# A change to a kernel

A Trainium2 kernel in raw Bass. Each change is traced through the code before it is run; then its result is given, and at the end why.

## The inputs

From the reference program:

~~~python
D_MODEL = 1024
BATCH = 1
SEQ = 512
DEPTH = 2
N_EVEN = (DEPTH + 1) // 2
N_ODD = DEPTH // 2
DN_ALPHA = (2 * DEPTH) ** 0.25
DN_BETA = (8 * DEPTH) ** -0.25
LN_EPS = 1e-5
RWKV_WIDTH = D_MODEL // 2
RWKV_HEAD_DIM = 64
RWKV_HEADS = RWKV_WIDTH // RWKV_HEAD_DIM
W_LORA = 64
A_LORA = 64
G_LORA = 128
RWKV_GN_EPS = 64e-5
RWKV_COLS = 3 * RWKV_WIDTH + W_LORA + A_LORA + G_LORA
RWKV_SPLITS = [RWKV_WIDTH, 2 * RWKV_WIDTH, 3 * RWKV_WIDTH, 3 * RWKV_WIDTH + W_LORA, 3 * RWKV_WIDTH + W_LORA + A_LORA]
LRU_WIDTH = D_MODEL // 2
LRU_BLOCKS = 8
LRU_BLOCK = LRU_WIDTH // LRU_BLOCKS
LRU_C = 8.0
LRU_CONV = 4
EVEN_IN = RWKV_COLS + 2 * LRU_WIDTH
EVEN_MIX = RWKV_WIDTH + LRU_WIDTH
CONF_WIDTH = D_MODEL // 2
CONF_CONV = 31
SSM_INNER = D_MODEL
SSM_HEAD_DIM = 64
SSM_HEADS = SSM_INNER // SSM_HEAD_DIM
SSM_GROUPS = 2
SSM_HEADS_PER_GROUP = SSM_HEADS // SSM_GROUPS
SSM_STATE = 128
SSM_CONV = 4
SSM_CHUNK = 128
SSM_XBC = SSM_INNER + 2 * SSM_GROUPS * SSM_STATE
N_MEM = 256
~~~

The reference program's inputs, by name, type and shape:

~~~text
x: float32 [1, 512, 1024]
mem: float32 [1, 256, 1024]
ev_w_in: float32 [1, 1024, 2816]
ev_mu: float32 [1, 1792]
ev_w0: float32 [1, 512]
ev_w2: float32 [1, 64, 512]
ev_a0: float32 [1, 512]
ev_a2: float32 [1, 64, 512]
ev_g2: float32 [1, 128, 512]
ev_k_k: float32 [1, 512]
ev_k_a: float32 [1, 512]
ev_r_k: float32 [1, 8, 64]
ev_gn_g: float32 [1, 512]
ev_gn_b: float32 [1, 512]
ev_lru_conv_w: float32 [1, 4, 512]
ev_lru_conv_b: float32 [1, 512]
ev_lru_wa: float32 [1, 8, 64, 64]
ev_lru_ba: float32 [1, 512]
ev_lru_wx: float32 [1, 8, 64, 64]
ev_lru_bx: float32 [1, 512]
ev_lru_lam: float32 [1, 512]
ev_w_out: float32 [1, 1024, 1024]
od_w_in: float32 [1, 1024, 3600]
od_cf_conv_w: float32 [1, 31, 512]
od_cf_conv_b: float32 [1, 512]
od_cf_ln_g: float32 [1, 512]
od_cf_ln_b: float32 [1, 512]
od_ssm_conv_w: float32 [1, 4, 1536]
od_ssm_conv_b: float32 [1, 1536]
od_dt_bias: float32 [1, 16]
od_a_log: float32 [1, 16]
od_d_skip: float32 [1, 16]
od_ssm_norm_g: float32 [1, 1024]
od_w_out: float32 [1, 1536, 1024]
xa_wq: float32 [2, 1024, 1024]
xa_wk: float32 [2, 1024, 1024]
xa_wv: float32 [2, 1024, 1024]
xa_wo: float32 [2, 1024, 1024]
ffn_w1: float32 [2, 1024, 4096]
ffn_w2: float32 [2, 4096, 1024]
ln_mix_g: float32 [2, 1024]
ln_mix_b: float32 [2, 1024]
ln_mem_g: float32 [2, 1024]
ln_mem_b: float32 [2, 1024]
ln_ffn_g: float32 [2, 1024]
ln_ffn_b: float32 [2, 1024]
~~~

## The kernel

This version passes the check below. Parts that the changes do not touch are left out, as marked.

~~~python
from collections import deque
from contextlib import ExitStack
import concourse.bass as bass
from concourse import mybir
F32 = mybir.dt.float32
F32R = mybir.dt.float32r
ALU = mybir.AluOpType
ACT = mybir.ActivationFunctionType
AX_X = mybir.AxisListType.X
P = 128
T = 512
D = 1024
KD = D // P
NT = T // P
MEM = 256
HALF = 512
CHUNK = 1024
W_SLOTS = 3
PAD = 4
PW = PAD + T
ALPHA = 4.0 ** 0.25
LN_EPS = 1e-5
GN_EPS = 64e-5
HEADS_XA = 4
D_FF = 4096
QUARTERS = 4
RC = 64
NRC = T // RC
RD = 64
SC = 128
NSC = T // SC
CONF_TAPS = 31
POOL_TAPS = 14
DVE_TAPS = CONF_TAPS - POOL_TAPS - 1
CP = 32
VARIANCE_ADDED = 5
ROWS_BY_POOL = {2: 2, 4: 7, 6: 10}
SQUARES_ADDED = {1: 8, 2: 11, 3: 12, 5: 13, 6: 14}
RUN_IN = 20
NEG_EXP_HALF = -0.6065306597126334
ORDER0 = [12, 13, 0, 1, 4, 5, 8, 9, 2, 3, 6, 7, 10, 11, 14, 15, 16, 17, 18, 19, 20, 21]
IN0 = [("in0_0", 2), ("in0_1", 4), ("in0_2", 4), ("in0_3", 2), ("in0_4", 2), ("in0_5", 2), ("in0_6", 2), ("in0_7", 4)]
PLACE0 = [(_name, _i) for _name, _count in IN0 for _i in range(_count)]
PLACE1 = [(("cgate", "cval")[_i % 2], _i // 2) for _i in range(8)] + [("dtin", 0)] + [("xbc", _i) for _i in range(12)] + \
    [("zin", _i) for _i in range(8)]
STREAM = []
for _l in range(2):
    STREAM += IN0 if _l == 0 else [("in1", 29)]
    STREAM += [(f"out{_l}", 8 if _l == 0 else 12),
               (f"k{_l}", 8), (f"v{_l}", 8), (f"q{_l}", 8), (f"wo{_l}", 8)]
    for _q in range(QUARTERS):
        STREAM += [(f"up{_l}_{_q}", 8), (f"down{_l}_{_q}", 8)]
FIRST = {}
_n = 0
for _name, _count in STREAM:
    FIRST[_name] = _n
    _n += _count
N_CHUNKS = _n
SOURCE = list(range(N_CHUNKS))
SOURCE[FIRST["in1"]:FIRST["in1"] + 8] = [FIRST["in1"] + _i for _i in (4, 0, 5, 1, 6, 2, 7, 3)]
VEC_TILES = [("mu", 14), ("w0", 4), ("a0", 4), ("kk", 4), ("ka", 4), ("rk", 4), ("gng", 4), ("gnb", 4),
             ("lcw", 16), ("lcb", 4), ("lba", 4), ("lbx", 4), ("lam", 4),
             ("ccw", CONF_TAPS * 4), ("ccb", 4), ("clg", 4), ("clb", 4),
             ("scw", 48), ("scb", 12), ("sng", 8), ("dsk", 8), ("lng", 48), ("lnb", 48), ("dtb", 1), ("alog", 1)]
VEC = {}
_n = 0
for _name, _count in VEC_TILES:
    VEC[_name] = _n
    _n += _count
N_VEC = _n
TILES = []
for _l in range(2):
    if _l == 0:
        TILES += [IN0[0], IN0[1], ("rdec0", 2), ("ra0", 2), IN0[2], ("rss0", 1), IN0[3], ("rnb0", 2), ("rbon0", 2), IN0[4],
                  IN0[5], ("rdec1", 2), ("ra1", 2), IN0[6], ("rss1", 1), ("in0_7", 2), ("rnb1", 2), ("in0_7", 2), ("rprod0", 8), ("rtok0", 8), ("rbon1", 2),
                  ("rw0", 2), ("rprod1", 8), ("rtok1", 8), ("lru", 8), ("rw1", 2)]
        for _v in range(1, 6):
            TILES += [(f"ryt0_{_v}", 1), (f"ryt1_{_v}", 1)]
            TILES += [(f"rz0_{_v}", 1), (f"rz1_{_v}", 1)]
        TILES += [("rgt0", 4), ("rgt1", 4), ("rg", 4), ("rat0", 4), ("rat1", 4)]
# ... lines 81 to 89 stand in the diff
            TILES += INSERTED.get(_i, []) + [(PLACE1[_i][0], 1)] + [("lnt0_2", 1)] * (_i == 1)
        TILES += [("csum", 1), ("yoff", 2), ("sbc0", 2), ("sbc1", 2)]
        for _h in range(8):
            TILES += [(f"sbc{_h + 2}", 2)] * (_h < 6) + [(f"sy{_h}", 1)]
            TILES += [("free csum", 0)] * (_h == 1) + [("free crb", 0)] * (_h == 4) + [("crb", 1)] * (_h == 2) + [("rsum", 1)] * (_h in (5, 7))
        TILES += [("out1", 4), ("rbc0", 1), ("free rsum", 0), ("rbc1", 1), ("free rsum", 1), ("turn", 4), ("out1", 4)]
    TILES += [(f"k{_l}", 8), (f"lnt{_l}_0", 6), (f"v{_l}", 2), (f"lnt{_l}_0", 2), (f"v{_l}", 2), (f"q{_l}", 6), (f"s{_l}", 2),
              (f"q{_l}", 1), (f"s{_l}", 2), (f"q{_l}", 1), (f"pt{_l}_0", 2), (f"s{_l}", 2), (f"pt{_l}_0", 2), (f"s{_l}", 2),
              (f"pv{_l}_0", 2), (f"pt{_l}_1", 2), (f"pv{_l}_0", 1), (f"pt{_l}_1", 2), (f"pv{_l}_0", 1), (f"pv{_l}_1", 4), (f"wo{_l}", 8),
              (f"lnt{_l}_1", 7)]
    for _q in range(QUARTERS):
        TILES += [(f"up{_l}_0", 2), (f"lnt{_l}_1", 1), (f"up{_l}_0", 6)] if _q == 0 else [(f"up{_l}_{_q}", 8)]
        TILES += [(f"down{_l}_{_q}", 8)]
    if _l == 0:
        TILES += [("lnt0_2", 7)]
TILES += [("gain", 4)]
BANK = {}
AFTER = {}
TILE_OWNER = []
_made = {}
_free = deque(range(8))
_last = [None] * 8
for _name, _count in TILES:
    if _name == "turn":
        _free.rotate(-_count)
        continue
    if _name in ("free cacc", "free rsum", "free csum", "free crb"):
        _free.append(BANK[_name[5:], _count])
        continue
    for _i in range(_made.get(_name, 0), _made.get(_name, 0) + _count):
        _b = _free.popleft()
        BANK[_name, _i] = _b
        AFTER[_name, _i] = _last[_b]
        _last[_b] = (_name, _i + 1)
        TILE_OWNER.append((_name, _i + 1))
        if _name not in ("cacc", "rsum", "csum", "crb"):
            _free.append(_b)
    _made[_name] = _made.get(_name, 0) + _count
TILES = [_tile for _tile in TILES if _tile[0] not in ("free cacc", "free rsum", "free csum", "free crb", "turn")]
FAMILY, BEFORE = {}, {}
_seen = {}
for _name, _count in TILES:
    _kind = _name.rstrip("0123456789_")
    FAMILY[_name] = _kind
    BEFORE.setdefault(_name, _seen.get(_kind, 0))
    _seen[_kind] = _seen.get(_kind, 0) + _count
GROUP = {"rdec": "rlora", "ra": "rlora", "rg": "rlora", "rgt": "rt", "rat": "rt",
         "cmean": "c", "csum": "c", "crb": "c"}
for _name in "rss rnb rbon rprod rtok rw lru ryt rz rback stok slast sxt sbt scb sst yoff sbc sy rbc".split():
    GROUP[_name] = _name
RELEASED = {("rst", 1): 3, ("rst", 2): 4, ("rst", 3): 7, ("rst", 4): 7,
            ("ro", 1): 3, ("ro", 2): 4, ("ro", 3): 7, ("ro", 4): 8}
MADE = {_kind: [] for _kind in GROUP.values()}
_n = 0
for _name, _i in TILE_OWNER:
    if FAMILY[_name] in GROUP:
        _n += 1
        MADE[GROUP[FAMILY[_name]]].append(_n)
def build(nc, x_tok, x_feat, mem_feat, weights, vectors, lora, lru_w, ln_rows, out):
    with ExitStack() as ctx:
        base = (nc.sbuf_base + 31) // 32 * 32
        place = {"at": base}
        def sb(name, shape, dt=F32, at=None):
            size = 4
            for n in shape[1:]:
                size *= n
            if at is None:
                at = place["at"]
                place["at"] = at + (size + 31) // 32 * 32
            return nc.alloc_sbuf_tensor_at(name, shape, dt, offset=at)
        w_raw = sb("w_raw", [P, W_SLOTS, CHUNK])
        w_hi = sb("w_hi", [P, W_SLOTS, CHUNK], F32R)
        w_lo = sb("w_lo", [P, W_SLOTS, CHUNK], F32R)
        h_at = place["at"]
        h = sb("h", [P, NT, D])
        act_at = place["at"]
        act_hi = sb("act_hi", [P, 12, T], F32R)
        act_lo = sb("act_lo", [P, 12, T], F32R)
        aux_at = place["at"]
        aux_hi = sb("aux_hi", [P, 8, T], F32R)
# ... lines 170 to 263 left out
        cacc = sb("cacc", [P, 4, T], at=after_p1 + 4 * (CP + T) * 4)
# ... lines 265 to 525 left out
        def _(pe):
# ... lines 527 to 935 left out
            def dt_tokens():
                pe.wait_ge(S("s_acum"), 1)
                for m in range(2):
                    o = take("stok", m)
# ... lines 940 to 942 left out
            def dt_last():
                o = take("slast", 0)
                pe.wait_ge(*out_sem("stok", 2))
                pe.matmul(o[:, 0:64], lastrow[:], stm[:, 1].rearrange("p c h -> p (c h)"), start=True, stop=True)\
                    .then_inc(S("mixer_mm"), 1)
            def values_to_tokens(c):
                pe.wait_ge(S("s_conv"), 8)
                for q in range(2):
                    o = take("sxt", 2 * c + q)
# ... lines 952 to 985 left out
            def channel_mean():
                o = take("cmean", 0)
                for j in range(4):
                    pe.wait_ge(S("cacc_out"), j + 1)
                    last = pe.matmul(o[:], ones[:], cacc[:, j], start=(j == 0), stop=(j == 3))
# ... lines 991 to 1141 left out
        def _(act):
# ... lines 1143 to 1414 left out
                values_hi(0, 2, 3)
                probs_hi(1, 2, 4)
                values_hi(0, 3, 4)
                values_hi(1, 0, 4)
                for i in range(7):
                    (chunk if i < 6 else ahead)(f"wo{l}", i)
                ln_std(3 * l + 1)
                split(FIRST[f"up{l}_0"] + 2)
                for k in range(KD):
                    feature_hi(l, 1, k)
            def mlp(l):
                for q in range(QUARTERS):
                    for i in range(8):
                        chunk(f"up{l}_{q}", i)
                        n = 8 * q + i
                        done(act.activation(stage[:, n % 2], bank(f"up{l}_{q}", i)[:], ACT.Relu), "up_out")
                        act.wait_ge(*of(f"up{l}_{q}", "_sq", i + 1))
                        done(act.activation(aux_hi[:, i], stage[:, 2 + n % 2], ACT.Copy), "up_hi")
                    for i in range(8 if q < 3 else 7):
                        (chunk if i < 6 or q < 3 else ahead)(f"down{l}_{q}", i)
                ln_std(3 * l + 2)
                if l == 0:
                    split(FIRST["in1"] + 2)
            for i in range(8):
                (chunk if i < 7 else ahead)("out0", i)
                if i == 2:
                    memory_in(0)
                if i == 4:
                    memory(0)
            attention(0)
            mlp(0)
            for k in range(KD):
                feature_hi(0, 2, k)
            def conf_product(n):
                j, k = divmod(n, POOL_TAPS)
                src = cu[:, j, CP - (CONF_TAPS - 1) + k:CP - (CONF_TAPS - 1) + k + T]
                added = (POOL_TAPS - 1) * j + k
                if k == 0:
                    act.wait_ge(S("cval_out"), j + 1)
                    if j >= 2:
                        act.wait_ge(S("cacc_out"), j - 1)
                    done(act.activation(cacc2[:, j % 2], src, ACT.Copy, scale=V("ccw", j)), "c_prod")
                else:
                    if added > 2:
                        act.wait_ge(S("pool_add"), added - 2)
                    done(act.activation(cprod[:, added % 2], src, ACT.Copy, scale=V("ccw", 4 * k + j)), "c_prod")
            def conf_first(j):
                act.wait_ge(S("cval_out"), j + 1)
                act.wait_ge(*out_sem(*AFTER["cacc", j]))
                at = CP - (CONF_TAPS - 1) + POOL_TAPS
                done(act.activation(bank("cacc", j)[:], cu[:, j, at:at + T], ACT.Identity, bias=V("ccb", j),
                                    scale=V("ccw", 4 * POOL_TAPS + j)), "c_first")
            def ssd_first(m):
                if m >= 2:
                    act.wait_ge(S("s_conv"), m - 1)
                done(act.activation(sconv[:, m % 2], bank("xbc", m)[:], ACT.Identity, bias=V("scb", m),
                                    scale=V("scw", 36 + m)), "s_first")
            def head_row(hp):
                if hp >= 3:
                    act.wait_ge(*made("sbc", 2 * hp - 4))
                else:
                    act.wait_ge(S("masks"), 2)
                for q in range(2):
                    hd = 2 * hp + q
                    done(act.activation(head_sums[hp % 3][:, q], to_sums[:], ACT.Copy, scale=heads16[0:HK, hd:hd + 1]),
                         "s_head")
            def ssd_gate(m):
                act.wait_ge(S("xbc_out"), m + 1)
                done(act.activation(p1[:, XS + m, PAD:PW], sconv[:, m % 2], ACT.Silu), "s_conv")
            for i in range(29):
                chunk("in1", i)
                stg, n = PLACE1[i]
                if stg == "cgate":
                    done(act.activation(p1[:, 4 + n, PAD:PW], bank(stg, n)[:], ACT.Sigmoid), "cgate_out")
                elif stg == "dtin":
                    done(act.activation(p1[0:16, DT, PAD:PW], bank(stg, n)[0:16], ACT.Identity,
                                        bias=vec[0:16, VEC["dtb"]:VEC["dtb"] + 1]), "dtin_out")
                elif stg == "xbc":
                    ssd_first(n)
                elif stg == "zin":
# ... lines 1495 to 1502 stand in the diff
                if i == 8:
                    ahead("in1", 9)
                    raw = p1[0:16, DT, PAD:PW]
                    step(act.activation(sdt[:, 0], raw, ACT.Abs))
                    step(act.activation(sdt[:, 0], sdt[:, 0], ACT.Exp, scale=-1.0))
                    step(act.activation(small[0:16, 200:201], vec[0:16, VEC["alog"]:VEC["alog"] + 1], ACT.Exp))
                    done(act.activation(sdt[:, 0], sdt[:, 0], ACT.Ln, bias=1.0), "s_sums")
                if i == 12:
                    act.wait_ge(S("s_acum"), 1)
                    done(act.activation(sums_hi[:], sdt[:, 1], ACT.Copy), "s_sums")
                if i == 22:
                    act.wait_ge(S("s_alo"), 1)
                    step(act.activation(to_sums[0:16], sums_hi[:].bitcast(F32), ACT.Copy))
                    step(act.activation(from_sums[64:80], sums_hi[:].bitcast(F32), ACT.Copy))
                    done(act.activation(from_sums[96:112], to_sums[32:48], ACT.Copy), "s_sums")
                if 10 <= i < 22:
                    ssd_gate(i - 10)
                if i == 17:
                    act.wait_ge(*made("slast", 1))
                    done(act.activation(stm[:, 3], bank("slast", 0)[:, 0:64].rearrange("p (c h) -> p c h", c=NSC),
                                        ACT.Copy), "slast_out")
                if i == 22:
                    act.wait_ge(S("s_dte"), 1)
                    step(act.activation(stm[:, 2], stm[:, 2], ACT.Exp))
                    step(act.activation(stm[:, 3], stm[:, 3], ACT.Exp))
                    done(act.activation(small[:, GROWTH:GROWTH + 64], stm[:, 1].rearrange("p c h -> p (c h)"), ACT.Exp),
                         "s_dtee")
                if i == 23:
                    for q in range(2):
                        act.wait_ge(*made("sbt", q + 1))
                        done(act.activation(bt[:, 2 * q:2 * q + 2].rearrange("p c n -> p (c n)"), bank("sbt", q)[:],
                                            ACT.Copy), "sbt_out")
                if i == 25:
                    act.wait_ge(S("cacc_out"), 4)
                    for g in range(2):
                        act.wait_ge(*made("scb", g + 1))
                        done(act.activation(cbt[:, g], bank("scb", g)[:], ACT.Copy), "scb_out")
                    for g in range(2):
                        act.wait_ge(*made("sst", g + 1))
                        done(act.activation(prev[:, 0, g * HALF:g * HALF + HALF], bank("sst", g)[:], ACT.Copy), "sst_out")
                if i == 26:
                    head_row(0)
                    head_row(1)
                    ahead("in1", 27)
                    for j in range(4):
                        act.wait_ge(S("c_cent"), j + 1)
                        done(act.activation(csq[:, j], cacc[:, j], ACT.Square), "c_sq")
            split(FIRST["out1"] + W_SLOTS)
            def decays(hp):
                for m in range(2):
                    act.wait_ge(*made("sbc", 2 * hp + m + 1))
                    if hp >= 2:
                        act.wait_ge(*made("sy", hp - 1))
                    dst = mts[:, 2 * (hp % 2):2 * (hp % 2) + 2, 256 * m:256 * m + 256]
                    done(act.activation(dst.rearrange("p q (c l) -> p c q l", c=2),
                                        bank(f"sbc{hp}", m)[:].rearrange("p (c q l) -> p c q l", c=2, q=2), ACT.Exp),
                         "sbc_out")
            def mix_hi(first, last):
                for i in range(first, last):
                    act.wait_ge(S("mix_f1"), i - 3)
                    done(act.activation(act_hi[:, i], p1[:, YT1[i], PAD:PW], ACT.Copy), "mix_hi")
            def root(g):
                act.wait_ge(S("rsum_mm"), g + 1)
                at = RROOT + 4 * g
                done(act.activation(small[:, at:at + 4], bank("rsum", g)[:, 0:4], ACT.Sqrt, bias=eps[:, 0:1],
                                    scale=1.0 / 512), "rsum_out")
            decays(0)
            decays(1)
            head_row(3)
            act.wait_ge(*made("c", 2))
            done(act.activation(small[:, CROOT:CROOT + 4], bank("csum", 0)[:, 0:4], ACT.Sqrt, bias=eps[:, 0:1],
                                scale=1.0 / 512), "csum_out")
            def conf_gate(j):
                act.wait_ge(S("crb_out"), 1)
                step(act.activation(cacc[:, j], cacc[:, j], ACT.Silu, bias=V("clb", j), scale=V("clg", j)))
                done(act.activation(act_hi[:, j], cacc[:, j], ACT.Copy), "conf_hi")
            for hp in range(8):
                if hp < 6:
                    decays(hp + 2)
                if hp in (1, 3):
# ... lines 1583 to 1605 left out
        def _(dve):
# ... lines 1607 to 2000 left out
                        row_max(0)
                        row_max(1)
                    if i == 6:
                        inverse_sums(0, 2)
                        row_max(2)
                        row_max(3)
                inverse_sums(2, 4)
                probs_lo(0, 0, 2)
                row_max(4)
                row_max(5)
                row_max(6)
                inverse_sums(4, 5)
                probs_lo(0, 2, 4)
                inverse_sums(5, 6)
                row_max(7)
                inverse_sums(6, 7)
                split(FIRST[f"wo{l}"] + W_SLOTS)
                inverse_sums(7, 8)
                values_lo(0, 0, 2)
                probs_lo(1, 0, 2)
                values_lo(0, 2, 3)
                probs_lo(1, 2, 4)
                values_lo(0, 3, 4)
                values_lo(1, 0, 4)
                for half in range(2):
                    for i in range(4 - half):
                        (chunk if i < 3 - half else ahead)(f"wo{l}", 4 * half + i)
                        if half == 0:
                            scale_rows(3 * l, i)
                            shift_rows(3 * l, i)
                    residual(f"wo{l}", half, True, 3 * l + 1)
                for k in range(KD):
                    feature_lo(l, 1, k)
            def mlp(l):
                for q in range(QUARTERS):
                    for i in range(8):
                        chunk(f"up{l}_{q}", i)
                        n = 8 * q + i
                        dve.wait_ge(*of(f"up{l}_{q}", "_out", i + 1))
                        done(tt(stage[:, 2 + n % 2], stage[:, n % 2], stage[:, n % 2], MUL), "up_sq")
                        dve.wait_ge(*of(f"up{l}_{q}", "_hi", i + 1))
                        done(tt(aux_lo[:, i], stage[:, 2 + n % 2], f(aux_hi[:, i]), SUB), "up_lo")
                    for half in range(2):
                        at_end = half if q == QUARTERS - 1 else 0
                        for i in range(4 - at_end):
                            (chunk if i < 3 - at_end else ahead)(f"down{l}_{q}", 4 * half + i)
                            if q == 0 and half == 0:
                                scale_rows(3 * l + 1, i)
                                shift_rows(3 * l + 1, i)
                        residual(f"down{l}_{q}", half, q == 0, 3 * l + 2 if q == QUARTERS - 1 else None)
            dve.wait_ge(S("h_moved"), 16)
            for half in range(2):
                for i in range(4):
                    (chunk if i < 3 else ahead)("out0", 4 * half + i)
                    if half and i == 0:
                        memory(0)
                residual("out0", half, True, 0)
            attention(0)
            mlp(0)
            for k in range(KD):
                feature_lo(0, 2, k)
            def conf_taps(first, last):
                for n in range(first, last):
                    j, k = divmod(n, DVE_TAPS)
                    k += POOL_TAPS + 1
                    at = CP - (CONF_TAPS - 1) + k
                    acc = bank("cacc", j)[:]
                    dve.wait_ge(S("c_first"), j + 1)
                    step(stt(acc, cu[:, j, at:at + T], V("ccw", 4 * k + j), acc, MUL, ADD))
            def conf_sum(j):
                dve.wait_ge(S("pool_add"), (POOL_TAPS - 1) * (j + 1))
                done(tt(cacc[:, j], bank("cacc", j)[:], cacc2[:, j % 2], ADD), "cacc_out")
            def ssd_conv(m):
                x_, d_ = bank("xbc", m), sconv[:, m % 2]
                dve.wait_ge(S("s_first"), m + 1)
                for k in range(1, 4):
                    ins = stt(d_[:, k:T], x_[:, 0:T - k], V("scw", 12 * (3 - k) + m), d_[:, k:T], MUL, ADD)
                    if k < 3:
                        step(ins)
                    else:
# ... lines 2081 to 2087 stand in the diff
                for q in range(2):
                    dve.wait_ge(*made("sxt", 2 * c + q + 1))
                    done(tt(by_head(xdt(c)[:, q * HALF:q * HALF + HALF]), by_head(bank("sxt", 2 * c + q)[:]),
                            bc(stm[:, 0, c, 8 * q:8 * q + 8], 64), MUL), "sxt_out")
            def next_state(c):
                for g in range(2):
                    dve.wait_ge(*out_sem("sst", 2 * c - 2 + g + 1))
                    cols = slice(g * HALF, g * HALF + HALF)
                    nxt = by_head(prev[:, c, cols])
                    step(tt(nxt, by_head(prev[:, c - 1, cols]), bc(stm[:, 3, c, 8 * g:8 * g + 8], 64), MUL))
                    dve.wait_ge(*made("sst", 2 * c + g + 1))
                    done(tt(nxt, nxt, by_head(bank("sst", 2 * c + g)[:]), ADD), "sst_out")
            def grown(c):
                dve.wait_ge(S("h_moved"), 32)
                for g in range(2):
                    dve.wait_ge(*made("yoff", 2 * c - 2 + g + 1))
                    done(tt(by_head(yoff[:, c - 1, g * HALF:g * HALF + HALF]), by_head(bank("yoff", 2 * c - 2 + g)[:]),
                            bc(done_of(GROWTH, c)[:, 8 * g:8 * g + 8], 64), MUL), "yoff_out")
            counts["sst_out"] = 2
            step(dve.memset(cu[:, :, 0:CP], 0.0))
            for i in range(29):
                if i < 10:
                    split(FIRST["in1"] + i + W_SLOTS)
                if i < 4:
                    scale_rows(2, i)
                    shift_rows(2, i)
                if 2 <= i < 10 and i % 2 == 0:
                    j = i // 2 - 1
                    dve.wait_ge(S("cgate_out"), j + 1)
                    dve.wait_ge(S("chunk_done"), FIRST["in1"] + i)
                    done(tt(cu[:, j, CP:CP + T], bank("cval", j)[:], p1[:, 4 + j, PAD:PW], MUL), "cval_out")
                if 10 <= i < 22:
                    ssd_conv(i - 10)
                if 20 <= i < 24:
                    values(i - 20)
                if i >= 10:
                    split(FIRST["in1"] + i + W_SLOTS)
                if i:
                    conf_taps(taps_by(i - 1), taps_by(i))
                if i in (10, 14, 20, 25):
                    conf_sum((10, 14, 20, 25).index(i))
                if i == 10:
                    dve.wait_ge(S("s_sums"), 1)
                    dve.wait_ge(S("masks"), 2)
                    raw = p1[0:16, DT, PAD:PW]
                    step(stt(sdt[:, 0], raw, 0.0, sdt[:, 0], ALU.max, ADD))
                    step(dve.tensor_scalar(raw, sdt[:, 0], small[0:16, 200:201], -1.0, MUL, MUL))
                    done(dve.tensor_tensor_scan(sdt[:, 1], m_scan[0:16], raw, 0.0, MUL, ADD), "s_acum")
                if i == 15:
                    for m in range(2):
                        dve.wait_ge(*made("stok", m + 1))
                        done(dve.tensor_copy(stm[:, m].rearrange("p c h -> p (c h)"), bank("stok", m)[:, 0:64]),
                             "stok_out")
                if i == 16:
                    dve.wait_ge(S("masks"), 4)
                    dve.wait_ge(S("s_sums"), 2)
                    done(tt(to_sums[32:48], sdt[:, 1], f(sums_hi[:]), SUB), "s_alo")
                if i == 18:
                    dve.wait_ge(S("slast_out"), 1)
                    done(tt(stm[:, 2], stm[:, 3], stm[:, 1], SUB), "s_dte")
                if i == 26:
                    next_state(1)
                    grown(1)
                if i == 27:
                    next_state(2)
                    dve.wait_ge(*made("c", 1))
                    for j in range(4):
                        ins = stt(cacc[:, j], bank("cmean", 0)[:], -1.0 / 512, cacc[:, j], MUL, ADD)
                        done(ins, "c_cent")
                    done(dve.tensor_copy(small[:, 255:256], small[:, 254:255]), "cmean_out")
                if i == 28:
                    grown(2)
            split(FIRST["out1"] + W_SLOTS)
            grown(3)
            def scores(hp):
                for n in (2 * hp, 2 * hp + 1):
                    dve.wait_ge(S("sbc_out"), 2 * hp + 2)
                    done(tt(mt(n), mt(n), cbt[:, hp // 4], MUL), "s_mt")
            def rstd(g):
                dve.wait_ge(S("rsum_out"), g + 1)
# ... lines 2168 to 2179 left out
            def conf_lo(j):
                dve.wait_ge(S("conf_hi"), j + 1)
                done(tt(act_lo[:, j], cacc[:, j], f(act_hi[:, j]), SUB), "mix_lo")
            def conf_norm(first, last):
                dve.wait_ge(*made("c", 3))
                for j in range(first, last):
                    step(tt(cacc[:, j], cacc[:, j], bank("crb", 0)[:], MUL))
# ... lines 2187 to 2294 left out
~~~

## The check

Each version is built for the chip and then run in the instruction-level simulator with its race detector on. The run must end, and the outputs must be finite and agree with the reference within bounds. A version can fail by a data race, a semaphore race, a deadlock, NaN or inf, wrong values, a read of memory that it has not written, or a refusal by the build. The simulator fills memory that was never written with NaN and refuses most reads of bytes that still belong to an earlier tile.

## Change 1, to the kernel above

~~~diff
--- before.py
+++ after.py
@@ -81,9 +81,9 @@
         TILES += [("rst", 4), ("ro", 4)]
         TILES += [("out0", 4), ("rback", 4), ("turn", 4), ("out0", 4)]
     else:
-        INSERTED = {2: [("cacc", 1)], 5: [("cacc", 1)], 8: [("cacc", 1)], 14: [("cacc", 1)],
-                    12: [("free cacc", 0)], 15: [("stok", 2)], 16: [("free cacc", 1)], 18: [("slast", 1)],
-                    20: [("sxt", 2)], 21: [("free cacc", 2), ("sxt", 2)], 22: [("sxt", 2)], 23: [("sxt", 2)],
+        INSERTED = {2: [("cacc", 1)], 5: [("cacc", 1)], 10: [("cacc", 1)],
+                    12: [("free cacc", 0)], 15: [("free cacc", 1), ("stok", 2)], 18: [("slast", 1)],
+                    20: [("cacc", 1), ("sxt", 2)], 21: [("free cacc", 2), ("sxt", 2)], 22: [("sxt", 2)], 23: [("sxt", 2)],
                     24: [("sbt", 2), ("scb", 2)], 25: [("sst", 2)], 26: [("free cacc", 3), ("sst", 2), ("yoff", 2)],
                     27: [("sst", 2), ("cmean", 1)], 28: [("yoff", 2)]}
         for _i in range(29):
@@ -1495,8 +1495,8 @@
                     done(act.activation(p1[:, ZS + n, PAD:PW], bank(stg, n)[:], ACT.Silu), "zin_out")
                 if i == 3:
                     act.wait_ge(S("h_ready"), NT * 3)
-                if i in (3, 5, 8, 14):
-                    conf_first((3, 5, 8, 14).index(i))
+                if i in (3, 5, 10, 20):
+                    conf_first((3, 5, 10, 20).index(i))
                 if i >= 3:
                     for n in range(3 * (i - 3), min(3 * (i - 2), 4 * POOL_TAPS)):
                         conf_product(n)
@@ -2081,7 +2081,7 @@
                         done(ins, "xbc_out")
             def taps_by(i):
                 at = [0, 0, 0, 3, 8, 13, 18, 22, 26, 29, 30, 31, 32]
-                return at[i] if i < 13 else min(32 + 2 * (i - 12), 50) if i < 22 else min(50 + 4 * (i - 21), 4 * DVE_TAPS)
+                return at[i] if i < 13 else min(32 + 2 * (i - 12), 3 * DVE_TAPS) if i < 22 else min(3 * DVE_TAPS + 4 * (i - 21), 4 * DVE_TAPS)
             def by_head(ap):
                 return ap.rearrange("p (h v) -> p h v", v=64)
             def values(c):
~~~

### Trace

1. The hunks:
   - `INSERTED`: `cacc` 2 takes its PSUM bank at trip 10 instead of 8, and `cacc` 3 at 20 instead of 14. `cacc` 1's bank is freed at 15 instead of 16.
   - ACT loop: `conf_first(2)` moves from trip 8 to 10 and `conf_first(3)` from 14 to 20 (`c_first`, `out_sem(*AFTER[...])`).
   - `taps_by`: the plateau becomes 48 instead of 50, then rises by 4 per trip to 64.

2. Tap ranges. `DVE_TAPS` = 31-14-1 = 16, so group j owns n = 16j..16j+15. The table reaches 32 at trip 12, closing j=1 before `conf_sum(1)` at 14. Trips 13..20 give 34, 36, ..., 48, so j=2 ends at trip 20. `conf_taps` stands before `conf_sum(2)` in that trip. Trip 21 is range(48, 48), empty. Trips 22..25 give 52, 56, 60, 64, and `conf_sum(3)` at 25 follows the last. No tap is lost or repeated.

3. Do taps start before their seed? `dve.wait_ge(S("c_first"), j + 1)` guards each. j=2 begins at DVE 13 with ACT seeding at 10; j=3 begins at DVE 22 with ACT seeding at 20. The seeds stay in order 0, 1, 2, 3, so the counts keep their meaning. `cval_out` 4 comes from DVE trip 8.

4. Banks, labelled 0..7 from the front of `_free` at in1 start. cgate0 0, cval0 1, lnt 2, cacc0 3, cgate1 4, cval1 5, cgate2 6, cacc1 7, cval2 0, cgate3 1, cval3 2, dtin 4, xbc0 5. Then cacc2 6 (after cgate2), xbc1 0, xbc2 1. Bank 3 is freed; xbc3 2, xbc4 4, xbc5 5. Bank 7 is freed; stok 0 and 1, xbc6 3, xbc7 2, xbc8 4, slast 5, xbc9 7, xbc10 0.

5. Trip 20: cacc3 takes 1, after stok1. `conf_first(3)` thus waits for stok's second release, `"stok_out"`, issued by DVE at 15 after its copy. That copy followed the PE write through `made("stok", m + 1)`, so ACT's whole-bank write is ordered behind both. Then sxt0 3, sxt1 2, xbc11 4. Bank 6 is freed; sxt2 5, sxt3 7, zin0 0, sxt4 3, sxt5 2, zin1 4, sxt6 6, sxt7 5, zin2 7.

6. Can PE reuse a cacc bank too early? xbc6 follows cacc0 (`cacc_out` 1, DVE 10), xbc9 follows cacc1 (`cacc_out` 2, DVE 14), sxt6 follows cacc2 (`cacc_out` 3, DVE 20). `done` sits on the `tt` that reads the bank, so the increment is the read's completion. `take` itself is left out; its waits come from the same `AFTER` table.

7. Is there a cycle near the tight trips? xbc11 needs xbc8's release at DVE 18, whose `s_first` 9 is ACT 17. zin0 needs xbc10's release at DVE 20, whose `s_first` 11 is ACT 19. zin1 needs xbc11 at DVE 21. DVE 22 needs `c_first` 4 from ACT 20, which needs chunk 20 and DVE 15. slast needs xbc5 and stok from DVE 15, while ACT 17 waits for slast; PE reaches it after chunk 17. Each edge leads to earlier work.

8. Trips 24 to 28: sbt 0, 3; scb 2, 4; zin3 6; sst0 5, sst1 7; zin4 0. Bank 1 is freed; sst2 3, sst3 2, yoff 4, 6; zin5 5; sst4 7, sst5 0; cmean 1; zin6 3; yoff 2, 4; zin7 6. zin3 waits for sxt6 at DVE 23. sst1 waits for zin2 at ACT 23, before ACT's sbt wait. sst3 and yoff0 need `scb_out` at ACT 25, which needs `cacc_out` 4 from DVE 25. That needs pool adds whose products ACT issued by trip 21. cmean follows cacc3. All of them resolve.

9. Does the tail change? The final queue is owned by zin5, sst4, sst5, cmean, zin6, yoff2, yoff3, zin7. Running the old table gives the same owner order with other bank numbers. Later tiles therefore inherit the same dependencies.

10. Products: j=2 starts at ACT 12 (n=28) waiting `cacc_out` 1, j=3 at ACT 17 (n=42) waiting `cacc_out` 2. DVE produces these at 10 and 14 without `c_first` 4, so moving the last seed to ACT 20 leaves no circle.

11. `made` counts only families in `GROUP`. cacc is not among them, and the relative order of the others is kept.

12. The riskiest new access is ACT seeding cacc3 in stok1's old bank. `act.wait_ge(*out_sem(*AFTER["cacc", j]))` closes it. No fault emerged, so the forecast is that the check is met.

Verdict before the run: it passes the check (chance of passing: 91 in 100).

### Result

The version passed the check. It also gave the right result on a Trainium2 chip.

## Why change 1 passed

A near version failed with a data race:

~~~text
PsumBankConflict: PSUM bank conflict (core 0): PE WRITE(bank0) and the earlier DVE WRITE(bank0) both use PSUM bank 0, partitions 0-31, and nothing orders them: the earlier instruction is DVE instruction #766 and engine PE is only synchronized with DVE instructions through #763.
[cut]
~~~

From that version to this one:

~~~diff
--- before.py
+++ after.py
@@ -2082,5 +2082,5 @@
             def taps_by(i):
                 at = [0, 0, 0, 3, 8, 13, 18, 22, 26, 29, 30, 31, 32]
-                return at[i] if i < 13 else min(32 + 2 * (i - 12), 3 * DVE_TAPS) if i < 22 else min(45 + 4 * (i - 21), 4 * DVE_TAPS)
+                return at[i] if i < 13 else min(32 + 2 * (i - 12), 3 * DVE_TAPS) if i < 22 else min(3 * DVE_TAPS + 4 * (i - 21), 4 * DVE_TAPS)
             def by_head(ap):
                 return ap.rearrange("p (h v) -> p h v", v=64)
~~~

The close place is the end of the fourth accumulator. `conf_taps(taps_by(i - 1), taps_by(i))` must finish group 3 (n = 48 to 63) before `conf_sum(3)` at trip 25, whose `cacc_out` increment lets the bank be reused. With `min(3 * DVE_TAPS + 4 * (i - 21), 4 * DVE_TAPS)` the ends for trips 22 to 25 are 52, 56, 60, 64, and the taps stand before the sum within a trip, so all 16 are in.

The near version has `45 + 4 * (i - 21)`: 49, 53, 57, 61, then 64 at trip 26. Taps 61, 62 and 63 then write `bank("cacc", 3)` after the sum. By `TILES`, that bank's next owner is `cmean`, a PE write ordered only behind `cacc_out`. The message fits: a PE write to bank 0, an earlier DVE write #766, and PE synchronized through #763 only. Likely #766 is one of the late taps and #763 the sum; the message names neither.

The rule comes from the code (a release must follow the last access) and the message. The Trainium skill's PSUM page says two engines on one bank and quadrant at once collide. The passing version's chip result was right; the near version on a chip is not run.

The trace in hindsight. The forecast was right. Step 2 decided it: ends "52, 56, 60, 64" with "`conf_sum(3)` at 25 follows the last", the property the near version lacks. Step 8 names the next owner of that bank, "cmean follows cacc3". The bank walk and both final queues recount the same; bank labels are relative, so its label 1 need not match the message's bank 0. Step 6 rested on the left-out `take`, and steps 7 and 8 on the left-out PE order; the pass settles that these waits hold and that no cycle forms. Step 12 named the seeding of cacc 3 as riskiest; it is ordered, but the near run failed at the taps' end.

To carry over. When a schedule formula for accumulator updates is changed, evaluate it at the trip of the releasing sum and confirm that the last update is issued before it, then find the bank's next owner.
